# A change to a kernel

A Trainium2 kernel in Tile. Each change is traced through the code before it is run; then its result is given, and at the end why.

## The inputs

From the reference program:

~~~python
D_MODEL = 2048
BATCH = 1
SEQ = 128
DEPTH = 2
DEC_BATCH = 1
DEC_SEQ = 128
PAST_LEN = 128
GRID_W = 64
HEAD_DIM = 128
MLA_HEADS = D_MODEL // (2 * HEAD_DIM)
MLA_Q_LORA = 3 * D_MODEL // 8
MLA_KV_LORA = D_MODEL // 4
MLA_NOPE_DIM = 128
MLA_ROPE_DIM = 64
MLA_V_DIM = 128
GQA_HEADS = D_MODEL // (2 * HEAD_DIM)
GQA_KV_HEADS = 2
DIFF_HEADS = D_MODEL // (2 * HEAD_DIM)
D_FF = ((8 * D_MODEL // 3 + 255) // 256) * 256
CONV_W = 3
ROPE_BASE = 10000.0
EPS = 1e-6
Q_BLOCK = 128
N_EVEN = (DEPTH + 1) // 2
N_ODD = DEPTH // 2
N_IN_AB = MLA_Q_LORA + MLA_KV_LORA + MLA_ROPE_DIM + (GQA_HEADS + 2 * GQA_KV_HEADS) * HEAD_DIM
N_IN_C = DIFF_HEADS * (2 * HEAD_DIM + 2 * HEAD_DIM + 2 * HEAD_DIM)
MLA_SCALE = (MLA_NOPE_DIM + MLA_ROPE_DIM) ** -0.5
HEAD_SCALE = HEAD_DIM ** -0.5
kernel_name = "hybrid_mla_gqa_diffattn_convffn_prefix_dit_step"
~~~

The reference program's inputs, by name, type and shape:

~~~text
x_prompt: float32 [1, 128, 2048]
x_sample: float32 [1, 128, 2048]
cache_mla_ckv: float32 [1, 1, 128, 512]
cache_mla_krope: float32 [1, 1, 128, 64]
cache_gqa_k: float32 [1, 1, 128, 2, 128]
cache_gqa_v: float32 [1, 1, 128, 2, 128]
cache_diff_k: float32 [1, 1, 128, 8, 2, 128]
cache_diff_v: float32 [1, 1, 128, 8, 256]
c: float32 [1, 2048]
c_ctx: float32 [2048]
w_ada: float32 [2, 2048, 12288]
b_ada: float32 [2, 12288]
g_norm_mix: float32 [2, 2048]
g_norm_ffn: float32 [2, 2048]
w_in_ab: float32 [1, 2048, 2880]
g_mla_q: float32 [1, 768]
w_mla_q_up: float32 [1, 768, 1536]
g_mla_kv: float32 [1, 512]
w_mla_kv_up: float32 [1, 512, 2048]
g_gqa_q: float32 [1, 128]
g_gqa_k: float32 [1, 128]
w_out_ab: float32 [1, 2048, 2048]
w_in_c: float32 [1, 2048, 6144]
lambda_q1: float32 [1, 128]
lambda_k1: float32 [1, 128]
lambda_q2: float32 [1, 128]
lambda_k2: float32 [1, 128]
g_diff_sub: float32 [1, 256]
w_out_c: float32 [1, 2048, 2048]
w_ffn_up: float32 [2, 2048, 11264]
w_ffn_conv: float32 [2, 3, 11264]
b_ffn_conv: float32 [2, 11264]
w_ffn_down: float32 [2, 5632, 2048]
g_final: float32 [2048]
~~~

## The kernel

This version passes the check below. Parts that the changes do not touch are left out, as marked.

~~~python
import math
from contextlib import ExitStack, contextmanager
import numpy as np
import concourse.bass as bass
import concourse.tile as tile
from concourse import mybir
from concourse._compat import with_exitstack
F32 = mybir.dt.float32
F32R = mybir.dt.float32r
BF16 = mybir.dt.bfloat16
AF = mybir.ActivationFunctionType
ALU = mybir.AluOpType
AX = mybir.AxisListType
PSUM = bass.MemoryType.PSUM
P = 128
D = 2048
KD = D // P
T = 128
NT = 2 * T
ROW = 2 * NT
SHIFT = 448
NL = 2
GRID_W = 64
EPS = 1e-6
MLA_SCALE = (128 + 64) ** -0.5
HEAD_SCALE = 128 ** -0.5
D_FF = 5632
NFF = D_FF // P
NQ = 2
KQ = NFF // NQ
TB = 16
LAMBDA_INIT = 0.8 - 0.6 * math.exp(-0.3 * 1)
_FIELDS = [
    ("ident", 128), ("ones", 128), ("inv", 5), ("mhalf", 16),
    ("rch", 128), ("rsh", 128), ("rcm", 128), ("rsm", 128),
    ("cond", 32), ("bada", NL * 6 * KD),
    ("gmix", NL * KD), ("gffn", NL * KD), ("gfin", 16),
# ... lines 38 to 40 left out
_AT = {}
# ... lines 42 to 45 left out
NCONST = _n
RATE = {"in": 0.5, "in3": 0.25, "heads": 0.85, "out0": 1.2, "c": 0.7, "outc": 0.7}
FRATE = {"up": 0.7, "down": 1.42}
PEW = {"heads": 1.0, "out0": 1.0, "c": 0.5}
QUIET = [4, 3, 3]
LATE = 3
FINE = 4
LAG = 2
AS_MADE = [(c, i - LAG * c) for i in range(KD + 2 * LAG) for c in (2, 1, 0) if 0 <= i - LAG * c < KD]
IN_TURN = ([(c, k) for k in range(12) for c in range(3)] + [(c, k) for c in range(3) for k in range(12, KD)])
LAST_LATE = ([(c, k) for c in range(3) for k in range(8)] + [(c, k) for c in range(3) for k in range(8, 14)]
             + [(c, k) for c in range(3) for k in range(14, KD)])
ROWS = [(0, j, q) for q in range(4) for j in (1, 0)]
# ... lines 59 to 63 left out
FEATS = [(0, 5, 1), (0, 5, 2), (0, 5, 3)]
# ... lines 65 to 67 left out
RLIMIT = {"ab": 20, "ffn0": 21, "c": 32, "ffn1": 33}
FLIMIT = {"ab": 0, "ffn0": 12, "c": 12, "ffn1": 15}
SUMMED = [22, 23, 24, 26, 27, 28, 30, 31]
INV = {2048: 0, 768: 1, 512: 2, 128: 3, 256: 4}
ENGINES = ["SP", "PE", "Activation", "DVE", "Pool"]
HOP = 120.0
BATCH = 600.0
PATIENCE = 2500.0
AHEAD = 450
REACH = 300
SLACK = 800.0
LEAD = 150
class Wall:
    engine = None
    def __init__(self, pools):
        self.pools, self.need, self.after, self.est = pools, None, [], 0.0
def AS_IS(i):
    return i
def size(ap):
    n = 1
    for s in ap.ap[1:]:
        n *= s[1]
    return n
# ... lines 91 to 100 left out
    at = b.offset % row
# ... lines 102 to 116 left out
class Op:
    def __init__(self, n, ins):
        self.n, self.ins = n, ins
        self.engine = str(ins.engine).split(".")[-1]
        self.after = []
# ... lines 122 to 128 left out
        self.bytes = 0
        if self.engine == "SP":
            o = ins.outs[0]
            self.bytes = 4 * size(o) * o.ap[0][1]
            self.cost = 330.0
        elif kind == "InstMatmult":
            mv = ins.ins[0]
            n = size(mv)
            self.main = mv.dtype == F32R
            self.late = 170.0
            if self.main:
                self.cost = n * 0.4427
                self.lo = ins.ins[1].bass_ap.tensor.name.startswith("wl")
            elif ins.outs[0].ap[0][1] == 32:
                self.cost = 0.43 * n
            else:
                self.cost = max((1 if ins.is_transpose else 2) * (n * 0.843 + 1), 110.0)
        elif self.engine == "DVE":
            if kind == "InstCustomDveAnt":
                self.cost, self.late, self.low = 138 + 1.042 * w, 160.0, True
            elif kind == "InstTensorScalarPtr" and two == 1 and w >= 128 and len(aps) <= 3:
                self.cost, self.late = 140 + 0.5 * w, 80.0
            else:
                self.cost, self.late = 80 + 1.045 * w, 80.0
            if aps[-1].ap[0][1] < 128:
                self.cost, self.late = self.cost + 95, 0.0
        elif self.engine == "Activation":
            self.cost, self.late = 160 + 0.84 * w, 40.0
            if kind == "InstActivation":
                self.cost += 60 + 140 * (len(ins.outs) > 1)
        else:
            self.cost = 1150.0 if kind == "InstTensorTensor" and w < 8 else 650 + 2.7 * w
class Order:
    def __init__(self, tc, nc):
        self.tc, self.nc = tc, nc
        self.home, self.turn = {}, {}
        self.gone, self.wall = {}, {}
    def tile(self, pl, ap, tag, bufs):
        name = ap.tensor.name
        key = (pl.id, tag)
        line = self.turn.setdefault(key, [])
        self.home[name] = (key, len(line), bufs or pl._bufs, pl.id, pl.space == PSUM)
        line.append(name)
    @contextmanager
    def pool(self, **kw):
        space = kw.get("space")
        with self.tc.tile_pool(**kw) as p:
            self.wall[p.id] = Wall(self.gone.get(space, ()))
            yield p
        self.gone[space] = self.gone.get(space, ()) + (p.id,)
    def settle(self):
        block = [i for i in self.nc.cur_bb.bb.instructions if type(i).__name__ != "BassTilePoolBoundary"]
        ops = [Op(n, i) for n, i in enumerate(block)]
        self.depend(ops)
        for line in self.place(ops).values():
            for a, b in zip(line, line[1:]):
                self.tie(b, a)
        for line in self.turn.values():
            firsts = [self.first[n] for n in line if n in self.first]
            for a, b in zip(firsts, firsts[1:]):
                if a.engine != b.engine:
                    self.tie(b, a)
    def tie(self, b, a):
        self.tc.add_manual_dep(b.ins, a.ins.name, mybir.DependencyInfo(
            mybir.DependencyClass.NoSync, mybir.DependencyReason.DATA), reason="order")
    def depend(self, ops):
        wrote, read, users = {}, {}, {}
        self.first = {}
        pool_users, walls = {}, []
        for op in ops:
            op.uses = []
            for aps, out in ((op.ins.ins, False), (op.ins.outs, True)):
                for a in aps:
                    b = getattr(a, "bass_ap", None)
                    if b is not None and b.tensor.name in self.home:
                        op.uses.append((b, out))
                        users.setdefault(b.tensor.name, {})[op] = True
                        pool_users.setdefault(self.home[b.tensor.name][3], {})[op] = True
        for op in ops:
            need = {}
            for b, out in op.uses:
                name = b.tensor.name
                m = 1 if self.home[name][4] else mask(b)
                for w, o in wrote.get(name, ()):
                    if w & m:
                        need[o] = True
                if m == 1 and not out:
                    for r, o in read.get(name, ()):
                        if o.engine == op.engine:
                            need.setdefault(o, False)
                if out:
                    for r, o in read.get(name, ()):
                        if r & m:
                            need[o] = True
                    wrote[name] = [(w, o) for w, o in wrote.get(name, ()) if w & ~m] + [(m, op)]
                    read[name] = [(r, o) for r, o in read.get(name, ()) if r & ~m]
                else:
                    read.setdefault(name, []).append((m, op))
                if name in self.first:
                    need.setdefault(self.first[name], False)
                else:
                    self.first[name] = op
                    key, n, bufs, pid, _ = self.home[name]
                    line = self.turn[key]
                    if n and line[n - 1] in self.first:
                        need.setdefault(self.first[line[n - 1]], False)
                    if n >= bufs:
                        for o in users.get(line[n - bufs], ()):
                            need.setdefault(o, True)
                    elif pid in self.wall:
                        wall = self.wall[pid]
                        if wall.need is None:
                            wall.need = {o: False for q in wall.pools for o in pool_users.get(q, ())}
                            walls.append(wall)
                        need[wall] = False
            need.pop(op, None)
            op.need = need
        for op in walls + ops:
            for o in op.need:
                o.after.append(op)
        self.walls = walls
    def place(self, ops):
        lines = {}
        ready = {}
        for op in self.walls + ops:
            op.left = len(op.need)
        done_walls = [w for w in self.walls if not w.left]
        def release(o, x):
            o.est = max(o.est, x)
            o.left -= 1
            if not o.left:
                if isinstance(o, Wall):
                    for k in o.after:
                        release(k, o.est)
                else:
                    ready.setdefault(o.engine, []).append(o)
                    dirty.add(o.engine)
        dirty = set(ENGINES)
        for op in ops:
            if not op.left:
                ready.setdefault(op.engine, []).append(op)
                op.est = 0.0
        engines = ENGINES
        for w in done_walls:
            for k in w.after:
                release(k, 0.0)
        mains = [o for o in ops if o.main]
        front = 0
        free = {e: 0.0 for e in engines}
        best = {e: None for e in engines}
        mode = ["r"]
        end_dma = [0.0]
        def choose(e):
            c = ready.get(e)
            if c and e != "PE":
                limit = mains[front].n + (AHEAD if e == "SP" else REACH) if front < len(mains) else 1 << 30
                c = [o for o in c if o.n <= limit]
            if not c:
                return None
            t = free[e]
            now = [o for o in c if o.est <= t + 30]
            if e == "PE":
                big = [o for o in now if o.main]
                sides = [o for o in now if not o.main]
                if big:
                    nxt = min(big, key=lambda o: o.n)
                    ripe = [o for o in sides if o.est + (0 if mode[0] == "f" else SLACK) <= t and o.n < nxt.n + LEAD]
                    if ripe and (mode[0] == "f" or nxt.lo and (sum(o.cost for o in ripe) >= BATCH
                                                               or t - min(o.est for o in ripe) >= PATIENCE)):
                        return t, min(ripe, key=lambda o: o.n)
                    return t, nxt
                if sides:
                    return t, min(sides, key=lambda o: o.n)
            elif now:
                o = min(now, key=lambda o: o.n)
                if o.low:
                    soon = [k for k in c if not k.low and k.est < t + o.cost * 0.5 and k.n < o.n + 400]
                    if soon:
                        o = min(soon, key=lambda k: k.est)
                        return o.est, o
                return t, o
# ... lines 310 to 312 left out
        while left:
# ... lines 314 to 332 left out
            free[e] = t + cost
            op.set = True
            dirty.add(e)
            if op.main:
# ... lines 337 to 339 left out
            for o in op.after:
                data = o.need[op] and not (e == "PE" and o.engine == "PE")
                release(o, (done + (35 if o.engine == e else HOP)) if data else t)
        return lines
@with_exitstack
def step_kernel(ctx: ExitStack, tc: tile.TileContext, A: dict):
# ... lines 346 to 348 left out
    keep = ctx.enter_context(tc.tile_pool(name="keep", bufs=1))
    wpool = ctx.enter_context(tc.tile_pool(name="wpool", bufs=3))
    tmp = ctx.enter_context(tc.tile_pool(name="tmp", bufs=2))
    small = ctx.enter_context(tc.tile_pool(name="small", bufs=4))
    pacc = ctx.enter_context(tc.tile_pool(name="pacc", bufs=3, space=PSUM))
    pmisc = ctx.enter_context(tc.tile_pool(name="pmisc", bufs=1, space=PSUM))
    ppool = {}
    def banks(name):
        return order.pool(name=name, bufs=1, space=PSUM)
    uid = [0]
    def nm(s):
        uid[0] += 1
        return f"{s}_{uid[0]}"
    def T_(pl, shape, tag, dt=F32, bufs=None):
        kw = {} if bufs is None else {"bufs": bufs}
        ap = pl.tile(shape, dt, tag=tag, name=nm(tag), **kw)
        order.tile(pl, ap, tag, bufs)
        return ap
# ... lines 367 to 369 left out
    def C(name):
        a, w = _AT[name]
        return cst[:, a:a + w]
    ident, ones = C("ident"), C("ones")
    def inv(n):
        a = _AT["inv"][0] + INV[n]
        return cst[:, a:a + 1]
# ... lines 377 to 383 left out
    def load_cw(l):
        ada["cw"] = T_(keep, [P, 4, 2 * NFF], "convw")
        (sp.dma_start(out=ada["cw"], in_=A["wconv"][:, l]))
    chains = []
    def step():
        for g in list(chains):
            if next(g, chains) is chains:
                chains.remove(g)
    def start(g):
        if next(g, chains) is not chains:
            chains.append(g)
    def flush():
        while chains:
            step()
    def stat_init():
        return {"acc": None, "n": 0, "last": None}
    def stat_add(st, src, n):
        st["n"] += 1
        if st["n"] == 1:
            st["acc"] = T_(keep, [P, NT], "sqacc")
            act.activation(st["acc"], src, AF.Square)
            return
        sq = T_(tmp, [P, NT], "sq", bufs=2)
        act.activation(sq, src, AF.Square)
        if st["n"] == n:
            st["last"] = sq
        else:
            pool.tensor_tensor(out=st["acc"], in0=st["acc"], in1=sq, op=ALU.add)
    def rstd(cols, n, factor=1.0, out=None):
        v = T_(small, [P, 2], "rv")
        at = 0
        for ps in cols:
            w = n // len(cols)
            dve.tensor_scalar(out=v[:, at:at + w], in0=ps, scalar1=EPS, scalar2=factor ** -2,
                              op0=ALU.add, op1=ALU.mult)
            at += w
        r = T_(small, [P, 2], "rr") if out is None else out
        pool.tensor_tensor(out=r[:, :n], in0=v[:, :n], in1=C("mhalf")[:, :n], op=ALU.pow)
        return r
    def bank():
        return T_(pmisc, [P, 512], "misc")
    def att_bank():
        return T_(ppool["att"], [P, 512], "att", bufs=3)
    def stat_rstd(st, width, bank=bank, **kw):
        ps = bank()
        for g in range(2):
            t = slice(g * T, (g + 1) * T)
            pe.matmul(ps[:, g:g + 1], st["acc"][:, t], inv(width), start=True, stop=False)
            pe.matmul(ps[:, g:g + 1], st["last"][:, t], inv(width), start=False, stop=True)
        return rstd([ps[:, 0:2]], 2, **kw)
    def diagonal(r, cols):
        dg = T_(tmp, [P, 2 * T], "diag", bufs=1)
        for i, c in enumerate(cols):
            dve.tensor_scalar(out=dg[:, i * T:(i + 1) * T], in0=ident, scalar1=r[:, c:c + 1],
                              scalar2=None, op0=ALU.mult)
        return dg
    def spread(dg, cols=(0, 1), bank=bank):
        ps = bank()
        n = len(cols) * T
        pe.matmul(ps[:, :n], ones, dg[:, :n], start=True, stop=True)
        return ps[:, :n]
    def split(out_hi, out_lo, src, pin=lambda i: i):
        pin(act.copy(out_hi, src))
        pin(dve.tensor_tensor(out=out_lo, in0=src, in1=out_hi.bitcast(F32), op=ALU.subtract))
    fine = [False]
    class Weights:
        def __init__(self, src, nblk, per_tile, cycle=0):
            self.src, self.nblk, self.per = src, nblk, per_tile
            self.cycle = cycle
            self.at, self.blocks = 0, []
            self.half = None
        def load(self):
            raw = T_(wpool, [P, 4, 512], "raw").rearrange("p g n -> p (g n)")
            sp.dma_start(out=raw, in_=self.src[self.at])
            self.at += 1
            return raw
        def ahead(self, pin):
            if not self.half:
                self.half = [self.load(), 0]
            raw, lo = self.half
            self.blocks += self.halves(raw, lo, pin)
            self.half = None if lo else [raw, 8]
        def halves(self, raw, lo, pin=lambda i: i):
            wh = T_(wpool, [P, 1024], "wh", F32R, bufs=4)
            wl = T_(wpool, [P, 1024], "wl", F32R, bufs=4)
            split(wh, wl, raw[:, lo * P:(lo + 8) * P], pin)
            return [(wh[:, b * P:(b + 1) * P], wl[:, b * P:(b + 1) * P]) for b in range(8)]
# ... lines 471 to 500 left out
        ps = [T_(pacc, [P, 512], "acc") for _ in range(3)]
# ... lines 502 to 517 left out
        ps = T_(pacc, [P, 512], "acc")
# ... lines 519 to 534 left out
    def load_half(j, h, tag):
        raws = [T_(wpool, [P, 4, 512], tag, **({"bufs": 2} if tag == "araw" else {})) for _ in range(2)]
        for t, raw in enumerate(raws):
            sp.dma_start(out=raw, in_=A["w_ada"][0, j, 0, 2 * h + t])
        return [raw.rearrange("p g n -> p (g n)").rearrange("p (b n) -> p b n", b=8) for raw in raws]
    def half_unit(j, h, raws, pin=lambda i: i):
        ps = T_(ppool["ada"], [P, 512], "ada", bufs=1)
        for k in range(KD):
            g = k % 4
            pin(pe.matmul(ps[32 * g:32 * g + 32, :NT], condw[:, k, :], raws[k // 8][:, k % 8],
                          start=(k < 4), stop=(k >= KD - 4), skip_group_check=True))
        am = T_(tmp, [P, 512], "am", bufs=1)
        act.copy(am[:, :NT], ps[:, :NT])
        pt = T_(ppool["ada"], [P, 512], "ada", bufs=1)
        for b in range(2):
            pe.transpose(pt[:, b * P:(b + 1) * P], am[:, b * P:(b + 1) * P], ident)
        at = slice(2 * h, 2 * h + 2)
# ... lines 552 to 555 left out
        if j == 1:
            dve.scalar_tensor_tensor(out=scl[:, 0, 0, at], in0=out, scalar=1.0,
                                     in1=vector("gmix", 0, 0, 0)[:, at], op0=ALU.add, op1=ALU.mult)
        if h == 1:
            done.add((0, j, 0))
    def vector(name, l, j, q):
        at = (l * _AT[name][1] // NL) + j * KD + 4 * q
        return C(name)[:, at:at + 4, None].to_broadcast([P, 4, 2])
    def ada_finish(l, j, q):
        got = dict(ada)
        def copy():
            am = T_(tmp, [P, 512], "am", bufs=1)
            act.copy(am, got["ps"])
            got["am"] = am
        def turn(pin=None):
            pt = bank() if pin else T_(ppool["ada"], [P, 512], "ada", bufs=1)
            pin = pin or (lambda i: i)
            for b in range(4):
                pin(pe.transpose(pt[:, b * P:(b + 1) * P], got["am"][:, b * P:(b + 1) * P], ident))
            out = mod[:, l, j, 4 * q:4 * q + 4]
            dve.tensor_reduce(out=out, in_=pt.rearrange("p (b g r) -> p b r g", b=4, g=4)[:, :, 0:2],
                              axis=AX.X, op=ALU.add)
            biased(l, j, q)
        return [copy, turn]
    def biased(l, j, q):
        out = mod[:, l, j, 4 * q:4 * q + 4]
        dve.tensor_tensor(out=out, in0=out, in1=vector("bada", l, j, q), op=ALU.add)
        scales(l, j, q, out)
    def scales(l, j, q, out):
        if j in (1, 4):
            dve.scalar_tensor_tensor(out=scl[:, l, j // 4, 4 * q:4 * q + 4], in0=out, scalar=1.0,
                                     in1=vector("gmix" if j == 1 else "gffn", l, 0, q),
                                     op0=ALU.add, op1=ALU.mult)
        done.add((l, j, q))
    def load_row():
        sp.dma_start(out=condb, in_=A["condb"])
        for r in range(2):
            (act.activation(condb[:, r], condb[:, r], AF.Silu))
    def feature_sum(unit, t, c, raw, junk):
        l, j, q = unit
        (dve.tensor_tensor_reduce(
            out=junk, in0=raw, in1=condb[:, c].rearrange("p (g n) -> p g n", g=4), scale=1.0, scalar=0.0,
            op0=ALU.mult, op1=ALU.add, accum_out=mod[:, l, j, 4 * q + t, c:c + 1]))
    def feature_step():
        l, j, q = FEATS[feat["i"]]
# ... lines 601 to 611 left out
    def sum_rows(t, raw, ps=None):
        if t == 0:
            ada["ps"] = ps or T_(ppool["ada"], [P, 512], "ada", bufs=1)
        for g in range(4):
            i = pe.matmul(ada["ps"][32 * g:32 * g + 32, :], condw[:, 4 * t + g, :], raw[:, g],
                          start=(t == 0), stop=(t == 3), skip_group_check=True)
            if pinned[0]:
                (i)
# ... lines 620 to 633 left out
        raw = ada["raw"]
# ... lines 635 to 653 left out
    def pump(rows, feats=0.0, until=None):
        until = until or RLIMIT[stage[0]]
        step()
        ada["due"] += rows
        while ada["due"] >= 0.25:
            if ada["i"] >= until and not later:
                ada["due"] = 0.0
                break
            dve_or_none = ada["i"] >= until or ada["i"] in SUMMED
            ada["due"] -= 0.25 if dve_or_none else 0.25 * ada["pew"]
            row_step(until)
        feat["due"] += feats
        while feat["due"] >= 1.0 and feat["i"] < FLIMIT[stage[0]]:
            feat["due"] -= 1.0
            feature_step()
    def ensure(l, j, qs=range(4)):
        for u in [(l, j, q) for q in qs]:
            while u in ROWS and ada["i"] <= ROWS.index(u):
                row_step()
            while u in FEATS and u not in done:
                feature_step()
            while u not in done:
                later.pop(0)()
    def norm_scale(st):
        return spread(diagonal(stat_rstd(st, D), (0, 1)))
    def modulate(hx, rb, l, which, chunks, fixed=False):
        pin = AS_IS if fixed else lambda i: i
        lows = []
        def low(c, h):
            eng = dve if (c % 4 == 0 if fixed else c % 2 == 0) else pool
            pin(eng.tensor_tensor(out=hx[:, c, NT:2 * NT], in0=h, in1=hx[:, c, :NT].bitcast(F32),
                                  op=ALU.subtract))
        for c in chunks:
            h = T_(tmp, [P, NT], "nt", bufs=4)
            pin(dve.tensor_tensor(out=h, in0=x[:, c], in1=rb, op=ALU.mult))
            for g in range(2):
                s = slice(g * T, (g + 1) * T)
                a_ = scl[:, l, which, c, g:g + 1]
                b_ = mod[:, l, 3 * which, c, g:g + 1]
                if g == 0:
                    pin(dve.tensor_scalar(out=h[:, s], in0=h[:, s], scalar1=a_, scalar2=b_,
                                          op0=ALU.mult, op1=ALU.add))
                else:
                    pin(act.activation(h[:, s], h[:, s], AF.Identity, scale=a_, bias=b_))
            pin(act.copy(hx[:, c, :NT], h))
            lows.append((c, h))
            if not fixed or len(lows) > 1:
# ... lines 701 to 710 left out
        def load_tile(t):
            raw = tile_(t)
            sp.dma_start(out=raw, in_=A["w_ada"][u[0], u[1], u[2], t])
            return raw
# ... lines 715 to 724 left out
        def last_rows():
            sum_rows(3, raws[3])
            rest[0]()
        def turn():
            rest[1](AS_IS)
        ps = first_three(W, lambda k: hx[:, k, :NT], lambda k: hx[:, k, NT:2 * NT],
                         AS_MADE if fixed else IN_TURN, lambda: sum_rows(2, raws[2]), fixed)
# ... lines 732 to 734 left out
    def residual(ps, l, which, c, st=None):
        for g in range(2):
            s = slice(g * T, (g + 1) * T)
            dve.scalar_tensor_tensor(out=x[:, c, s], in0=ps[:, s],
                                     scalar=mod[:, l, 3 * which + 2, c, g:g + 1],
                                     in1=x[:, c, s], op0=ALU.mult, op1=ALU.add)
        if st is not None:
            stat_add(st, x[:, c], KD)
    def rope(dst, src, heads, half, cn, sn):
        cb = C(cn)[:, None, :].to_broadcast([P, heads, T])
        sn_ = C(sn)
        t = T_(tmp, [P, 2, T], "rope", bufs=1)
        for a in range(0, P, 2 * half):
            lo, hi = slice(a, a + half), slice(a + half, a + 2 * half)
            for to, of in ((hi, lo), (lo, hi)):
                dve.tensor_tensor(out=t[to, :heads], in0=src[of],
                                  in1=sn_[of, None, :].to_broadcast([half, heads, T]), op=ALU.mult)
        dve.tensor_tensor(out=dst, in0=src, in1=cb, op=ALU.mult)
        dve.tensor_tensor(out=dst, in0=dst, in1=t[:, :heads], op=ALU.add)
    def softmax_parts(s, mx, sums, rs, const, p):
        nmx = T_(small, [P, 2], "nmx")
        dve.tensor_reduce(out=mx[:, 0:1], in_=s[:, 0:T], axis=AX.X, op=ALU.max)
        dve.tensor_reduce(out=mx[:, 1:2], in_=s[:, T:3 * T], axis=AX.X, op=ALU.max)
        if rs is None:
            dve.tensor_scalar(out=nmx, in0=mx, scalar1=-const, scalar2=None, op0=ALU.mult)
        else:
            dve.scalar_tensor_tensor(out=nmx, in0=mx, scalar=-1.0, in1=rs, op0=ALU.mult, op1=ALU.mult)
        for g, c in ((0, slice(0, T)), (1, slice(T, 3 * T))):
            act.activation(p[:, c], s[:, c], AF.Exp, bias=nmx[:, g:g + 1],
                           scale=const if rs is None else rs[:, g:g + 1],
                           accum_out=sums[:, g:g + 1])
    def transposed(pl, p):
        pt = T_(ppool["att"], [P, 512], "att", bufs=3)
        for b in range(3):
            pe.transpose(pt[:, b * T:(b + 1) * T], p[:, b * T:(b + 1) * T], ident)
        o = T_(pl, [P, 3 * T], "pT", bufs=2)
        act.copy(o, pt[:, :3 * T])
        return o
    def head_ab(pl, pairs, rs, v, hx, c):
        s = T_(ppool["att"], [P, 512], "att", bufs=3)
        for g, ks in ((0, slice(0, T)), (1, slice(T, 3 * T))):
            for i, (q, k) in enumerate(pairs):
                pe.matmul(s[:, ks], q[:, g * T:(g + 1) * T], k[:, ks],
                          start=(i == 0), stop=(i == len(pairs) - 1))
        mx = T_(small, [P, 2], "mx")
# ... lines 780 to 783 left out
        dve.reciprocal(out=rec, in_=sums)
        dve.tensor_scalar(out=p[:, :T], in0=p[:, :T], scalar1=rec[:, 0:1], scalar2=None, op0=ALU.mult)
        dve.tensor_scalar(out=p[:, T:], in0=p[:, T:], scalar1=rec[:, 1:2], scalar2=None, op0=ALU.mult)
        yield
        pT = transposed(pl, p)
        yield
        o = T_(ppool["att"], [P, 512], "att", bufs=3)
        pe.matmul(o[:, 0:T], v(0), pT[:, 0:T], start=True, stop=True)
        pe.matmul(o[:, T:NT], v(1), pT[:, T:2 * T], start=True, stop=False)
        pe.matmul(o[:, T:NT], v(2), pT[:, 2 * T:], start=False, stop=True)
        split(hx[:, c, :NT], hx[:, c, NT:2 * NT], o[:, :NT])
    def mixer_ab(hx, rb0, st):
        l = 0
        with order.pool(name="ab", bufs=1) as ab:
            with order.pool(name="abp", bufs=1) as pj:
                T_(ab, [P, SHIFT // 4], "pad")
                kv_in = T_(ab, [P, 4, 2, 3 * T], "kv_in", F32R)
                ckc = T_(pj, [P, 4, T], "ckc")
                kr = T_(ab, [P, 3 * T], "kr")
                kg = T_(ab, [P, 2, 3 * T], "kg")
                vg = T_(ab, [P, 3, 2, P], "vg")
                def caches():
                    (sp.dma_start(out=ckc, in_=A["cache_ckv"]))
                    split(kv_in[:, :, 0, T:2 * T], kv_in[:, :, 1, T:2 * T], ckc)
                    (sp.dma_start(out=kr[:, T:2 * T], in_=A["cache_krope"]))
                    (sp.dma_start(out=kg[:, :, T:2 * T], in_=A["cache_gqa_k"]))
                    (sp.dma_start(out=vg[:, 1], in_=A["cache_gqa_v"]))
# ... lines 811 to 813 left out
                rsm = T_(ab, [P, 2], "rsmla")
                pr = T_(pj, [P, 15, NT], "proj")
                ck, kb, vb = pr[:, 6:10], pr[:, 11:13], pr[:, 13:15]
                sq, sk = stat_init(), stat_init()
                def queries(c):
                    stat_add(sq, pr[:, c], 6)
                    t = T_(tmp, [P, NT], "nt", bufs=4)
                    act.activation(t, pr[:, c], AF.Identity, scale=C("gmq")[:, c:c + 1])
                    act.copy(ql[:, c, :NT], t)
                    dve.tensor_tensor(out=ql[:, c, NT:], in0=t, in1=ql[:, c, :NT].bitcast(F32),
                                      op=ALU.subtract)
                    if c == 5:
                        yield
                        yield
                        stat_rstd(sq, 768, factor=MLA_SCALE, out=rsm)
                def latents(c):
                    stat_add(sk, ck[:, c], 4)
                    if c == 3:
# ... lines 832 to 838 left out
                        for i in range(4):
                            dve.scalar_tensor_tensor(out=ck[:, i], in0=ck[:, i],
                                                     scalar=C("gmkv")[:, i:i + 1],
                                                     in1=rb, op0=ALU.mult, op1=ALU.mult)
                            for g, to in ((0, slice(0, T)), (1, slice(2 * T, 3 * T))):
                                split(kv_in[:, i, 0, to], kv_in[:, i, 1, to],
                                      ck[:, i, g * T:(g + 1) * T])
                        sp.dma_start(out=A["o_ckv"], in_=ck[:, :, 0:T])
                def key_rope():
                    act.copy(kr[:, 0:T], pr[:, 10, 0:T])
                    sp.dma_start(out=A["o_krope"], in_=kr[0:64, 0:T])
                    rope(kr[:, None, 2 * T:], pr[:, 10:11, T:], 1, 32, "rcm", "rsm")
                    yield
                def keys(c):
# ... lines 853 to 856 left out
                    for g in range(2):
                        pe.matmul(pst[:, g:g + 1], s2[:, g * T:(g + 1) * T], inv(128),
                                  start=True, stop=True)
                    r = rstd([pst[:, 0:2]], 2)
                    yield
                    dg = diagonal(r, (0, 1))
                    yield
                    dve.scalar_tensor_tensor(out=kb[:, c], in0=kb[:, c], scalar=C("gkn"),
                                             in1=spread(dg), op0=ALU.mult, op1=ALU.mult)
                    act.copy(kg[:, c, 0:T], kb[:, c, 0:T])
                    rope(kg[:, c:c + 1, 2 * T:], kb[:, c:c + 1, T:], 1, 64, "rch", "rsh")
                    if c == 1:
                        sp.dma_start(out=A["o_gqa_k"], in_=kb[:, :, 0:T])
                def values(c):
                    pt = T_(ppool["att"], [P, 512], "att", bufs=3)
                    for g in range(2):
                        pe.transpose(pt[:, g * T:(g + 1) * T], vb[:, c, g * T:(g + 1) * T], ident)
                    act.copy(vg[:, 0, c], pt[:, 0:T])
                    act.copy(vg[:, 2, c], pt[:, T:NT])
                    if c == 1:
                        sp.dma_start(out=A["o_gqa_v"], in_=vg[:, 0])
                    yield
# ... lines 879 to 891 left out
                def part(W, k0, n, first, rate, between=None, **kw):
                    for c in range(23):
                        ps = gemm(W.chunk(), lambda k: hx[:, k0 + k, :NT], lambda k: hx[:, k0 + k, NT:2 * NT])
                        to = pr[:, c] if c < 15 else qb[:, c - 15]
                        if first:
                            act.copy(to, ps)
                        else:
                            dve.tensor_tensor(out=to, in0=to, in1=ps, op=ALU.add)
                        if between:
                            between(c)
                        pump(rate, **kw)
                second = {}
                def second_half(c):
                    if c == 2:
                        second[1] = load_half(1, 1, "araw")
                    elif c == 8:
                        half_unit(1, 1, second[1])
                        second[0] = load_half(0, 1, "araw")
                    elif c == 15:
                        half_unit(0, 1, second[0])
                    elif c > 15:
                        pump(2 * RATE["in"], until=4)
                for h in range(2):
                    modulate(hx, rb0, 0, 0, range(2 * h, 2 * h + 2))
                    W = Weights(A["w_in_ab"][3 * h:3 * h + 3], 2, 8, cycle=23)
                    if h == 0:
                        part(W, 0, 2, True, 0, second_half)
                    else:
                        part(W, 2, 2, False, 2 * RATE["in"], until=4)
                W = Weights(A["w_in_ab"][6:], 4, 4, cycle=23)
# ... lines 922 to 932 left out
            with order.pool(name="abh", bufs=1) as hp:
# ... lines 934 to 936 left out
                WQ = Weights(A["w_q_up"], 6, 2)
                WK = Weights(A["w_kv_up"], 4, 4)
# ... lines 939 to 941 left out
                def gqa_query(h):
                    s2 = T_(tmp, [P, NT], "sq", bufs=2)
                    act.activation(s2, qb[:, h], AF.Square)
                    act.activation(qb[:, h], qb[:, h], AF.Identity, scale=C("gqn"))
                    yield
                    pst = T_(pmisc, [P, 512], "misc")
                    for g in range(2):
                        pe.matmul(pst[:, g:g + 1], s2[:, g * T:(g + 1) * T], inv(128),
                                  start=True, stop=True)
                    rstd([pst[:, 0:2]], 2, HEAD_SCALE, rsb[:, h])
                    rope(qb[:, h:h + 1, T:], qb[:, h:h + 1, T:], 1, 64, "rch", "rsh")
                def gqa(h):
                    k = kg[:, h // 4]
                    return head_ab(hp, [(qb[:, h], k)], rsb[:, h], lambda b: vg[:, b, h // 4], o, 8 + h)
                def mla(h, qnh, qrh, knh, vh):
                    half = slice(64 * (h % 2), 64 * (h % 2) + 64)
                    return head_ab(hp, [(qnh, knh), (qrh[half], kr[half])], rsm,
                                   lambda b: vh[:, b], o, h)
                flush()
                start(gqa_query(0))
                for h in range(8):
                    if h % 2 == 0:
                        for i in range(2):
                            ps = gemm(WQ.chunk(), qh, qlo)
                            qn[h + i] = T_(hp, [P, NT], "qn", bufs=4)
                            act.copy(qn[h + i], ps)
                            pump(RATE["heads"])
                        ps = gemm(WQ.chunk(), qh, qlo)
                        ev = T_(tmp, [P, NT], "nt", bufs=4)
                        act.copy(ev, ps)
                        qr = T_(hp, [P, NT], "qr", bufs=2)
                        act.copy(qr[:, 0:T], ev[:, 0:T])
                        rope(qr[:, None, T:], ev[:, None, T:], 1, 32, "rcm", "rsm")
                        pump(RATE["heads"])
                    if h < 7:
                        start(gqa_query(h + 1))
                    start(gqa(h))
                    ps = gemm(WK.chunk(), kh, klo, 3 * T)
                    kn = T_(hp, [P, 3 * T], "kn", bufs=2)
                    act.copy(kn, ps)
                    pump(RATE["heads"])
                    ps = gemm(WK.chunk(), kh, klo, 3 * T)
                    vt = T_(hp, [P, 3 * T], "vt", bufs=2)
                    act.copy(vt, ps)
                    pump(RATE["heads"])
                    def values_and_head(h, vt, *a):
                        pt = T_(ppool["att"], [P, 512], "att", bufs=3)
                        for b in range(3):
                            pe.transpose(pt[:, b * T:(b + 1) * T], vt[:, b * T:(b + 1) * T], ident)
                        vm = T_(hp, [P, 3, P], "vm", bufs=2)
                        act.copy(vm.rearrange("p b d -> p (b d)"), pt[:, :3 * T])
                        yield
                        yield from mla(h, *a, vm)
                    start(values_and_head(h, vt, qn[h], qr, kn))
                flush()
        ensure(l, 2)
        ada["pew"] = PEW["out0"]
        W = Weights(A["w_out_ab"], KD, 1)
        oh, ol = (lambda k: o[:, k, :NT]), (lambda k: o[:, k, NT:2 * NT])
        for c in range(KD):
            fine[0] = c >= KD - QUIET[1]
            residual(gemm(W.chunk(), oh, ol, first=8), l, 0, c, st)
            pump(RATE["out0"] if c < KD - QUIET[1] else 0)
    def mixer_c(cp, hx, W, ready, todo, st):
        l = 1
        lm = T_(cp, [P, 2], "lm")
        la = C("lam")
        dve.tensor_tensor(out=lm, in0=la[:, 0:2], in1=la[:, 2:4], op=ALU.mult)
        ps = att_bank()
        (pe.matmul(ps[:, 0:2], ones, lm, start=True, stop=True))
        ex = T_(cp, [P, 2], "ex")
        act.activation(ex, ps[:, 0:2], AF.Exp)
        nlam = T_(cp, [P, 1], "nlam")
        dve.scalar_tensor_tensor(out=nlam, in0=ex[:, 1:2], scalar=-LAMBDA_INIT, in1=ex[:, 0:1],
                                 op0=ALU.add, op1=ALU.subtract)
        xh, xl = (lambda k: hx[:, k, :NT]), (lambda k: hx[:, k, NT:2 * NT])
        product = lambda: ready.pop(0) if ready else gemm(W.chunk(), xh, xl, between=todo.pop(0) if todo else None)
        T_(cp, [P, SHIFT // 4 - 24], "pad")
        o_all = T_(cp, [P, KD, ROW], "oall", F32R)
        def project(h):
            q = T_(cp, [P, 2, NT], "dq", bufs=2)
            k = T_(cp, [P, 2, 3 * T], "dk", bufs=2)
            v = T_(cp, [P, 3, 2 * P], "dv", bufs=2)
            sp.dma_start(out=k[:, :, T:2 * T], in_=A["cache_diff_k"][:, 2 * h:2 * h + 2])
            sp.dma_start(out=v[:, 1], in_=A["cache_diff_v"][:, h])
            quiet = h == 0
            fine[0] = False
            summed = h == 7 and ada["i"] in SUMMED and ada["t"] == 0
            rate = 0 if quiet or summed else RATE["c"]
            for dst, to in ((q, T), (k, 2 * T)):
                for i in range(2):
                    ev = T_(cp, [P, NT], "dev", bufs=2)
                    act.copy(ev, product())
                    act.copy(dst[:, i, 0:T], ev[:, 0:T])
                    rope(dst[:, i:i + 1, to:], ev[:, None, T:], 1, 64, "rch", "rsh")
                    pump(rate)
            sp.dma_start(out=A["o_diff_k"][:, 2 * h:2 * h + 2], in_=k[:, :, 0:T])
            pt = T_(ppool["att"], [P, 512], "att", bufs=3)
            for i in range(2):
                ev = T_(cp, [P, NT], "dev", bufs=2)
                act.copy(ev, product())
                pump(rate)
                for g in range(2):
                    pe.transpose(pt[:, g * NT + i * P:g * NT + (i + 1) * P],
                                 ev[:, g * T:(g + 1) * T], ident)
            act.copy(v[:, 0], pt[:, 0:NT])
            act.copy(v[:, 2], pt[:, NT:])
            sp.dma_start(out=A["o_diff_v"][:, h], in_=v[:, 0])
            return q, k, v
        def attend(h, q, k, v):
            mx = T_(small, [P, 2, 2], "dmx")
            sums = T_(small, [P, 2, 2], "dsums")
            pj = []
            for j in range(2):
                s = T_(ppool["att"], [P, 512], "att", bufs=3)
                for g, ks in ((0, slice(0, T)), (1, slice(T, 3 * T))):
                    pe.matmul(s[:, ks], q[:, j, g * T:(g + 1) * T], k[:, j, ks],
                              start=True, stop=True)
                p = T_(cp, [P, 3 * T], f"p{j}", bufs=1)
                softmax_parts(s, mx[:, j], sums[:, j], None, HEAD_SCALE, p)
                pj.append(p)
            rec = T_(small, [P, 2, 2], "drec")
            dve.reciprocal(out=rec, in_=sums)
            nl = T_(small, [P, 2], "nl")
            dve.tensor_scalar(out=nl, in0=rec[:, 1], scalar1=nlam, scalar2=None, op0=ALU.mult)
            for g, ks in ((0, slice(0, T)), (1, slice(T, 3 * T))):
                dve.tensor_scalar(out=pj[1][:, ks], in0=pj[1][:, ks], scalar1=nl[:, g:g + 1],
                                  scalar2=None, op0=ALU.mult)
                dve.scalar_tensor_tensor(out=pj[0][:, ks], in0=pj[0][:, ks],
                                         scalar=rec[:, 0, g:g + 1], in1=pj[1][:, ks],
                                         op0=ALU.mult, op1=ALU.add)
            yield
            pT = transposed(cp, pj[0])
            yield
            o = T_(ppool["att"], [P, 512], "att", bufs=3)
            pe.matmul(o[:, 0:NT], pT[:, 0:T], v[:, 0], start=True, stop=True)
            pe.matmul(o[:, NT:], pT[:, T:2 * T], v[:, 1], start=True, stop=False)
            pe.matmul(o[:, NT:], pT[:, 2 * T:], v[:, 2], start=False, stop=True)
            ss = T_(small, [P, 2], "ss")
            on = T_(cp, [P, 2, NT], "on", bufs=1)
            for g in range(2):
                act.activation(on[:, g], o[:, g * NT:(g + 1) * NT], AF.Square,
                               accum_out=ss[:, g:g + 1])
            var = T_(small, [P, 2], "var")
            k2 = (1.0 - LAMBDA_INIT) ** -2
            dve.tensor_scalar(out=var, in0=ss, scalar1=k2 / 256, scalar2=k2 * EPS,
                              op0=ALU.mult, op1=ALU.add)
            pool.tensor_tensor(out=var, in0=var, in1=C("mhalf")[:, 0:2], op=ALU.pow)
            for g in range(2):
                dve.scalar_tensor_tensor(out=on[:, g], in0=o[:, g * NT:(g + 1) * NT],
                                         scalar=var[:, g:g + 1], in1=C("gsub"),
                                         op0=ALU.mult, op1=ALU.mult)
            yield
            pt = T_(ppool["att"], [P, 512], "att", bufs=3)
            for i in range(2):
                for g in range(2):
                    pe.transpose(pt[:, i * NT + g * T:i * NT + (g + 1) * T],
                                 on[:, g, i * P:(i + 1) * P], ident)
            src = pt.rearrange("p (i t) -> p i t", i=2)
            split(o_all[:, 2 * h:2 * h + 2, :NT], o_all[:, 2 * h:2 * h + 2, NT:2 * NT], src)
        for h in range(8):
            start(attend(h, *project(h)))
        flush()
        ensure(l, 2)
        W = Weights(A["w_out_c"], KD, 1)
        oh, ol = (lambda k: o_all[:, k, :NT]), (lambda k: o_all[:, k, NT:2 * NT])
        ready = first_three(W, oh, ol, LAST_LATE)
        for c in range(KD):
            fine[0] = c >= KD - QUIET[2]
            residual(ready.pop(0) if ready else gemm(W.chunk(), oh, ol), l, 0, c, st)
            pump(RATE["outc"] if c < KD - QUIET[2] else 0)
        ensure(l, 4)
        ensure(l, 3)
        while later:
            later.pop(0)()
    def ffn(hx, W, ready, todo, l, st):
        xh, xl = (lambda k: hx[:, k, :NT]), (lambda k: hx[:, k, NT:2 * NT])
        product = lambda: ready.pop(0) if ready else gemm(W.chunk(), xh, xl, between=todo.pop(0) if todo else None)
        WD = Weights(A["w_down"][l], KQ, TB)
        cw = ada["cw"]
        with order.pool(name=f"ffn{l}", bufs=1) as fp, banks(f"pffn{l}") as pf:
            feat["pool"] = pf
            feat["due"] = 0.0
            T_(fp, [P, SHIFT // 4], "pad")
            def conv(m):
                early = l > 0 and bool(ready)
                pin = AS_IS if early else lambda i: i
                ps = product()
                y = T_(fp, [P, NT], "cv", bufs=3)
                pin(act.activation(y, ps, AF.Identity, scale=cw[:, 1, m:m + 1], bias=cw[:, 3, m:m + 1]))
                y3 = y.rearrange("p (g t) -> p g t", g=2)
                p3 = ps.rearrange("p (g t) -> p g t", g=2)
                pin(dve.scalar_tensor_tensor(out=y3[:, :, 1:], in0=p3[:, :, :T - 1],
                                             scalar=cw[:, 0, m:m + 1], in1=y3[:, :, 1:],
                                             op0=ALU.mult, op1=ALU.add))
                pin(dve.scalar_tensor_tensor(out=y3[:, :, :T - 1], in0=p3[:, :, 1:],
                                             scalar=cw[:, 2, m:m + 1], in1=y3[:, :, :T - 1],
                                             op0=ALU.mult, op1=ALU.add))
                if early:
                    W.ahead(pin)
                return y
            def up(q):
                gs = []
                for i in range(q * KQ, (q + 1) * KQ):
                    rate = 0 if i < LATE else FRATE["up"]
                    fine[0] = False
                    gate = conv(i)
                    pump(0, rate)
                    val = conv(NFF + i)
                    pump(0, rate)
                    act.activation(gate, gate, AF.Silu)
                    dve.tensor_tensor(out=val, in0=gate, in1=val, op=ALU.mult)
                    g = T_(fp, [P, ROW], "g", F32R, bufs=KQ)
                    split(g[:, :NT], g[:, NT:2 * NT], val)
                    gs.append(g)
                    if l == 0 and i == LATE - 1:
                        load_row()
                return gs
            def down(gs, q):
                for c in range(KD):
                    quiet = q == NQ - 1 and c >= KD - QUIET[0]
                    fine[0] = quiet
                    ps = gemm(WD.chunk(), lambda k: gs[k][:, :NT], lambda k: gs[k][:, NT:2 * NT])
                    residual(ps, l, 1, c, st if q == NQ - 1 else None)
                    pump(0, 0 if quiet else FRATE["down"])
# ... lines 1167 to 1173 left out
    with banks("pab") as ppool["ada"]:
# ... lines 1175 to 1178 left out
        ps = [bank(), att_bank()]
# ... lines 1180 to 1190 left out
        W = Weights(A["w_up"][0], KD, 1)
# ... lines 1192 to 1196 left out
    with order.pool(name="cc", bufs=1) as cp, banks("pc") as ppool["ada"]:
        ada["pool"] = cp
        ppool["att"] = ppool["ada"]
        W = Weights(A["w_in_c"], KD, 1)
        hx, ready, todo = modulated(st, 1, 0, W, True)
        load_cw(1)
        st = stat_init()
        ada["pew"] = PEW["c"]
        mixer_c(cp, hx, W, ready, todo, st)
        W = Weights(A["w_up"][1], KD, 1)
        hx, ready, todo = modulated(st, 1, 1, W, True)
    stage[0] = "ffn1"
    st = stat_init()
    ffn(hx, W, ready, todo, 1, st)
    rb = norm_scale(st)
    for c in range(KD):
        dve.scalar_tensor_tensor(out=x[:, c], in0=x[:, c], scalar=C("gfin")[:, c:c + 1], in1=rb,
                                 op0=ALU.mult, op1=ALU.mult)
        if c % 4 == 3:
            sp.dma_start(out=A["o_y"][:, c - 3:c + 1], in_=x[:, c - 3:c + 1])
    order.settle()
def _rope_tables(rot_dim):
    n_rows = T // GRID_W
    row = np.repeat(np.arange(n_rows), GRID_W).astype(np.float32)
    col = np.tile(np.arange(GRID_W), n_rows).astype(np.float32)
    n_freq = rot_dim // 4
    freqs = np.float32(10000.0) ** (-np.arange(n_freq, dtype=np.float32) / np.float32(n_freq))
    ang = np.concatenate([row[:, None] * freqs, col[:, None] * freqs], axis=-1).astype(np.float32)
    c, s = np.cos(ang).T, np.sin(ang).T
    reps = P // rot_dim
    return (np.concatenate([c, c] * reps).astype(np.float32),
            np.concatenate([s, -s] * reps).astype(np.float32))
def _feat(v):
    v = v.reshape(*v.shape[:-1], -1, P)
    return np.moveaxis(v, -1, 0)
def _blocks(w, order, per_tile):
    k, m = w.shape
    w = w.reshape(k // P, P, m // P, P)[:, :, order]
    w = w.transpose(2, 1, 0, 3)
    n = len(order)
    w = w.reshape(n // per_tile, per_tile, P, k).transpose(0, 2, 1, 3)
    return np.ascontiguousarray(w.reshape(n // per_tile, P, per_tile * k))
def _tiles(*chunks):
    b = np.concatenate([c.reshape(len(c), P, -1, P).swapaxes(1, 2).reshape(-1, P, P) for c in chunks])
    return b.reshape(-1, TB, P, P).swapaxes(1, 2).reshape(-1, P, TB * P)
def _layout(i):
# ... lines 1243 to 1245 left out
    f["inv"] = np.tile(np.array([1 / n for n in INV], np.float32), (P, 1))
    f["mhalf"] = np.full((P, 16), -0.5, np.float32)
    f["rch"], f["rsh"] = _rope_tables(128)
    f["rcm"], f["rsm"] = _rope_tables(64)
    f["cond"] = np.stack([_feat(i["c_ctx"]), _feat(i["c"][0])], -1)
# ... lines 1251 to 1268 left out
    a["cache_diff_v"] = i["cache_diff_v"][0, 0]
    a["w_ada"] = i["w_ada"].reshape(NL, 4, 4, P, 6, 4, 512).transpose(0, 4, 5, 1, 3, 2, 6).copy()
    for j in (1, 0):
        w = i["w_ada"][0][:, j * D:j * D + 512].reshape(2, 8, P, 2, 256)
# ... lines 1273 to 1299 left out
_OUTS = {
# ... lines 1301 to 1303 left out
def kernel(**inputs):
# ... lines 1305 to 1308 left out
    A = {}
    for n, a in arrays.items():
        A[n] = nc.dram_tensor(n, a.shape, F32, kind="ExternalInput").ap()
    for n, s in _OUTS.items():
        A[n] = nc.dram_tensor(n, s, F32, kind="ExternalOutput").ap()
    with tile.TileContext(nc, schedule_with_timeline_sim=True) as tc:
        step_kernel(tc, A)
    r = _run(nc, [arrays], core_ids=[0]).results[0]
# ... lines 1317 to 1327 left out
~~~

## The check

Each version is built for the chip and then run in the instruction-level simulator with its race detector on. The run must end, and the outputs must be finite and agree with the reference within bounds. A version can fail by a data race, a semaphore race, a deadlock, NaN or inf, wrong values, a read of memory that it has not written, or a refusal by the build. The simulator fills memory that was never written with NaN and refuses most reads of bytes that still belong to an earlier tile. Tile gives a tile its slot at its first write; tiles of one tag take their slots in the order in which the code first writes them, while other ready work may be reordered; a deadlock over slots is found when the kernel is built. The race detector takes semaphore waits and drains, with what follows from them, as order. Queue order serves between TensorE's matmuls and transposes, except in the row-tile case below; on another engine it does not order a compute instruction's write after an earlier compute instruction's read, whatever the distance. It also counts as data races, when nothing orders them, two engines on one PSUM bank and 32-partition quadrant, reads included; two matmuls from different row tiles of one tiling mode into one bank and quadrant; and two Pool instructions in which different Q7 cores both read or both write the same 16 partitions, the cores being counted from each operand's start partition. A wait on an engine's compute instruction covers its earlier compute instructions. Most reads of SBUF or PSUM bytes last written under another tensor's name are refused, padding included.

## Change 1, to the kernel above

~~~diff
--- before.py
+++ after.py
@@ -216,6 +216,8 @@
                     for r, o in read.get(name, ()):
                         if o.engine == op.engine:
                             need.setdefault(o, False)
+                        else:
+                            need[o] = True
                 if out:
                     for r, o in read.get(name, ()):
                         if r & m:
@@ -1030,10 +1032,15 @@
             rate = 0 if quiet or summed else RATE["c"]
             for dst, to in ((q, T), (k, 2 * T)):
                 for i in range(2):
-                    ev = T_(cp, [P, NT], "dev", bufs=2)
-                    act.copy(ev, product())
-                    act.copy(dst[:, i, 0:T], ev[:, 0:T])
-                    rope(dst[:, i:i + 1, to:], ev[:, None, T:], 1, 64, "rch", "rsh")
+                    ps = product()
+                    sh = T_(cp, [P, T], "dsh", bufs=2)
+                    act.copy(sh[64:], ps[:64, T:])
+                    act.copy(sh[:64], ps[64:, T:])
+                    act.copy(dst[:, i, 0:T], ps[:, 0:T])
+                    turned = dst[:, i, to:to + T]
+                    dve.tensor_tensor(out=turned, in0=ps[:, T:], in1=C("rch"), op=ALU.mult)
+                    dve.tensor_tensor(out=sh, in0=sh, in1=C("rsh"), op=ALU.mult)
+                    dve.tensor_tensor(out=turned, in0=turned, in1=sh, op=ALU.subtract)
                     pump(rate)
             sp.dma_start(out=A["o_diff_k"][:, 2 * h:2 * h + 2], in_=k[:, :, 0:T])
             pt = T_(ppool["att"], [P, 512], "att", bufs=3)
@@ -1065,8 +1072,7 @@
             nl = T_(small, [P, 2], "nl")
             dve.tensor_scalar(out=nl, in0=rec[:, 1], scalar1=nlam, scalar2=None, op0=ALU.mult)
             for g, ks in ((0, slice(0, T)), (1, slice(T, 3 * T))):
-                dve.tensor_scalar(out=pj[1][:, ks], in0=pj[1][:, ks], scalar1=nl[:, g:g + 1],
-                                  scalar2=None, op0=ALU.mult)
+                act.activation(pj[1][:, ks], pj[1][:, ks], AF.Identity, scale=nl[:, g:g + 1])
                 dve.scalar_tensor_tensor(out=pj[0][:, ks], in0=pj[0][:, ks],
                                          scalar=rec[:, 0, g:g + 1], in1=pj[1][:, ks],
                                          op0=ALU.mult, op1=ALU.add)
~~~

### Trace

1. The diff, hunk by hunk.
   - `Order.depend`: a read of a tile with `m == 1` now also needs every earlier read on a different engine (`need[o] = True`).
   - `project`, loop over `(q, T), (k, 2 * T)`: the `ev` staging tile and the `rope` call go. `ps = product()` is read directly from its "acc" bank by three ACT copies and one DVE multiply. The new tag is "dsh", [P, 128], bufs=2, in `cp`. The `turned` slice of `dst` is written by DVE.
   - `attend`: the scaling of `pj[1][:, ks]` by `nl` moves from DVE to ACT, in place.

2. Hunk 1, can the new edges form a cycle? `read.get(name)` holds only ops already visited in program order. The added edge therefore runs from an earlier op to a later one, as do the edges from `wrote` and `first`. For slot edges, `for o in users.get(line[n - bufs], ())` lists all users of the old tile, including any that come later in the program. That matters only if an old tile is used after tile n's first write. Step 6 checks this for the new tags.

3. Hunk 1, other readers. `m = 1 if self.home[name][4] else mask(b)`: an SBUF operand whose mask happens to be 1 would also get cross-engine read edges. The lines of `mask` are partly left out, but even in that case the edges are forward and only restrict the order. An op meeting itself in the list is on its own engine, takes the `setdefault` branch and is removed by `need.pop(op, None)`. In `place`, candidates of every engine but PE are cut at `mains[front].n + REACH` (`AHEAD` for SP). Everything the front matmul needs has a smaller n, so more forward edges cannot hide a needed op behind that limit. Part of the loop in `place` is not printed.

4. Does the ordering agree with what Tile enforces? Tile serializes two engines on the same bank within one tensor, reads included, in traced order: ACT copies first, DVE multiply next. Without hunk 1, `place` could have put that DVE multiply and everything behind it in an order that ignores the ACT reads, and `tie` would fix it. With hunk 1 the DVE read has `need` on all three ACT reads, so the per-engine lines from `place` follow the same direction as Tile's edges.

5. Is there a PSUM collision? The accesses to one `ps` are: matmul writes, `act.copy(sh[64:], ps[:64, T:])`, `act.copy(sh[:64], ps[64:, T:])`, `act.copy(dst[:, i, 0:T], ps[:, 0:T])`, then `dve.tensor_tensor(out=turned, in0=ps[:, T:], ...)`. No data dependency links the third copy to the DVE read, since `dst[:, i, 0:T]` and `turned` are disjoint. The Trainium skill's PSUM page says that ScalarE-read against VectorE-read on one bank and quadrant raises the collision error, even at disjoint columns. The closing line is Tile's tracking of same-bank pairs within a tensor, which gives a real wait there. The other two copies precede the third on ACT, and a wait on an engine's compute instruction covers its earlier compute instructions.

6. Slots. "acc" has 3 banks. On head 0, `ready` supplies three of them: q0, q1 and k0 pop them. k1 calls `gemm`, whose tile must wait for the first to be released. The last reader of q0's bank is now the DVE multiply of trip 0, traced before trip 1, so no use follows the refill. A middle head (h=3) runs four gemms here, each bank read completely before the next `product()`. At h=7 the same holds. For "dsh", trips 0 and 1 take the two slots and trip 2 waits for trip 0's final subtract, already traced. Head 1's first trip is tile 4 and needs tile 2. All first writes of "dsh" are by ACT, in code order. "dev" is left with two tiles per head, in the v part, and its first writes are all by ACT.

7. Shape of `ps`. `gemm` and `first_three` are partly left out. `conv` does `ps.rearrange("p (g t) -> p g t", g=2)` on the same kind of `product()` and combines it with slices of y's two T-wide groups, and the v part copies it into an [P, 256] `ev`. So `ps` is [P, 256] and `ps[:, T:]` is [P, 128], matching `sh`, `turned` and `C("rch")`. `turned` for q is columns 128:256 of 256, and for k it is 256:384 of 384. Both are inside.

8. Values: does the sign survive? `_rope_tables` builds the second table as `[s, -s]`, so partitions 0–63 hold s and 64–127 hold -s. The old `rope` multiplied src[of] by sn[of] and added. Low half: lo·c + hi·(-s). High half: hi·c + lo·s. New: `sh[:64]` holds the high half and is multiplied by s; `sh[64:]` holds the low half and is multiplied by -s. With `op=ALU.subtract`, the low half is lo·c - hi·s and the high half is hi·c - (lo·(-s)) = hi·c + lo·s. These are identical. The changed table row is made good by the subtract.

9. Initialized bytes. `sh` is covered on all 128 partitions by the two half copies before `in0=sh`. For q, `dst[:, i, 0:T]` and `turned` cover all 256 columns. For k, the cached DMA fills T:2T, ACT 0:T, DVE 2T:3T. The `o_diff_k` store reads `k[:, :, 0:T]`, written by ACT from `ps[:, 0:T]`. For a new q tile the first write is still `act.copy(dst[:, 0, 0:T], ...)`, ahead of DVE's `turned`, which gets the edge to `self.first[name]`.

10. Operand rules. The multiply has one PSUM input and one SBUF input, within VectorE's limit of one PSUM tensor input. The two SBUF-only operations have both inputs starting at partition 0, so the differing-quadrant hang does not arise. ACT reads PSUM at partition 0 or 64 and writes SBUF at the other, 64 partitions each, fp32, element aligned. DVE's in-place forms are `sh` on `sh` and `turned` on `turned` with exactly equal patterns, fp32 with two inputs, so no 2-port mode splits them.

11. Removed waits. DVE no longer waits on the copy to `ev`. Its read of `ps` must instead wait on the matmuls, which Tile tracks through the PSUM tensor (and through the ACT reads of step 5). DVE's multiply of `sh` waits on the ACT copies that wrote it. The refill of the bank waits for DVE through the tile release.

12. Hunk 3. `nl` is written by DVE, then read by ACT as a [P, 1] scale; the same form without bias appears in `queries`. p1 is written by Exp on ACT, rewritten in place by ACT, then read by DVE in `scalar_tensor_tensor`. For g=0 the columns are 0:128, for g=1 they are 128:384. ACT's g=1 write is disjoint from DVE's g=0 read. The next head's Exp into p1 (bufs=1) waits for the release after the g=1 DVE read. The result is the same product in fp32. Identity with scale nl replaces a plain multiply, and `accum_out` is untouched.

13. Space. "dsh" adds 2 × 512 B = 1 KiB per partition to `cp`. The pools' totals include tiles on unprinted lines, so the sum cannot be formed. Growth is small.

14. Weighing. No printed line gives a fault. The riskiest access is DVE's `in0=ps[:, T:]` beside ACT's unrelated copy of `ps[:, 0:T]` in one bank. It is closed by Tile's same-bank serialization together with the new `need[o] = True`, which keeps the hand-made order in the same direction. The remaining doubt is space and unprinted builder lines. The forecast is that the version passes.

Verdict before the run: it passes the check (chance of passing: 86 in 100).

### Result

The version passed the check.

## Why change 1 passed

A near version deadlocked:

~~~text
DeadlockException: Deadlock detected!
Tile raw_2096_14582 (needed by I-14583, InstDMACopy from kernel.py::481) is waiting for a slot of tag 'raw' of pool 'wpool' (bufs=3); all of that tag's slots are held by raw_2046_14299, raw_2069_14412, raw_2077_14482.
Tile acc_2064_14347 (needed by I-14348, InstMatmult from kernel.py::523) is waiting for a slot of tag 'acc' of pool 'pacc' (bufs=3); all of that tag's slots are held by acc_2031_14124, acc_2032_14125, acc_2033_14126.
Tile dsh_2061_14336 (needed by I-14337, InstTensorCopy from kernel.py::1035) is waiting for a slot of tag 'dsh' of pool 'cc' (bufs=2); all of that tag's slots are held by dsh_2059_14322, dsh_2060_14329.
[cut]
~~~

From that version to this one:

~~~diff
--- before.py
+++ after.py
@@ -217,4 +217,6 @@
                         if o.engine == op.engine:
                             need.setdefault(o, False)
+                        else:
+                            need[o] = True
                 if out:
                     for r, o in read.get(name, ()):
~~~

The place most likely to break is one "acc" bank read by two engines. ACT runs `act.copy(dst[:, i, 0:T], ps[:, 0:T])`, then DVE runs `dve.tensor_tensor(out=turned, in0=ps[:, T:], in1=C("rch"), op=ALU.mult)`. No bytes link the two reads, but Tile serializes two engines on one bank within a tensor in traced order. `settle` ties each engine's instructions in the order that `place` computed. The lines `else:` and `need[o] = True` give `place` the same ACT-to-DVE edge, so its order cannot contradict Tile's over that bank.

The near version lacks only those two lines. There `place` could put the DVE multiply ahead of work that the earlier ACT reads needed, while Tile made that multiply wait for those reads. The message fits: the three 'acc' slots stay with acc_2031 to acc_2033, the two 'dsh' slots with dsh_2059 and dsh_2060, and the `InstTensorCopy` that first writes dsh_2061 waits, as do the matmul on acc_2064 and the DMA into raw_2096. The message names waiting tiles, not the cross-engine edge, so the exact pair is likely rather than shown. The deciding rule, same-bank serialization, comes from Tile's behaviour, and the code of `depend` shows that the near version did not model it between reads on two engines; the message shows the resulting deadlock over slots, not every edge of the cycle.

On a chip. No chip run of this version is shown, and a pass in the simulator leaves that open.

The trace in hindsight. The forecast was right. Step 4 decided it: without the new edge `place` can fix an order that ignores the ACT reads, and with it the order follows Tile's. Step 6 stands: no bank read in this loop is used after its refill. Step 8's signs recount correctly: lo·c − hi·s and hi·c + lo·s. Step 13's 2 × 512 B = 1 KiB is right. Steps 3, 7 and 13 rested on left-out lines (`mask`, part of `place`, `gemm`, the pool totals); the result settles the shape of `ps` and the space.

To carry over. When a kernel fixes its own issue order and a change makes two engines read one PSUM bank, check that its dependency model includes the read-to-read edge that Tile adds for that bank; otherwise the two orders can close a cycle over slots.
